# A change to a kernel

A Trainium2 kernel in raw Bass. Each change is traced through the code before it is run; then its result is given, and at the end why.

## The inputs

From the reference program:

~~~python
D_MODEL = 1024
BATCH = 1
SEQ = 256
DEPTH = 4
N_MIXERS = 3
N_MEM = 256
GRID_W = 64
HEAD_DIM = 64
ROPE_THETA = 10000.0
LN_EPS = 1e-5
RMS_EPS = 1e-6
MASK_VALUE = -1e30
FNET_GROUPS = 4
GQA_Q_HEADS = D_MODEL // HEAD_DIM
GQA_KV_HEADS = GQA_Q_HEADS // 4
Q_BLOCK = 128
DIL_PAIRS = ((128, 1), (512, 4), (2048, 16))
DIL_GROUPS = len(DIL_PAIRS)
DIL_HEADS = D_MODEL // HEAD_DIM
DIL_WIDTH = DIL_GROUPS * DIL_HEADS * HEAD_DIM
MEM_HEADS = 4
MEM_WIDTH = MEM_HEADS * HEAD_DIM
BRANCH_WIDTH = D_MODEL
INNER = BRANCH_WIDTH + MEM_WIDTH
TAIL = INNER + MEM_WIDTH
COLS_A = TAIL
COLS_B = GQA_Q_HEADS * HEAD_DIM + 2 * GQA_KV_HEADS * HEAD_DIM + TAIL
COLS_C = 3 * DIL_WIDTH + TAIL
N_LAYERS_A = (DEPTH + 2) // 3
N_LAYERS_B = (DEPTH + 1) // 3
N_LAYERS_C = DEPTH // 3
DEEPNORM_ALPHA = (2.0 * DEPTH) ** 0.25
DEEPNORM_BETA = (8.0 * DEPTH) ** -0.25
DEPTH_2 = 2
CHUNK = 128
D_MIX = D_MODEL
GMLP_HEADS = 4
GMLP_HEAD_DIM = 64
GMLP_W = GMLP_HEADS * GMLP_HEAD_DIM
SSD_HEADS = 6
def setup_inputs(seed=0):
    out = dict(first_inputs(seed))
    for name, value in second_inputs(seed + 1).items():
        if name != "x":
            out[name + "_2"] = value
    return out
def setup_inputs(seed=0):
    import zlib
    import numpy as np
    out = dict(_drawn_inputs(seed))
    spreads = {}
    factors = {'mem': 2.999,
     'w_mem_kv': 2.778,
     'q_norm_g': 8.0,
     'k_norm_g': 8.0,
     'gmlp_v_norm_g_2': 21.351,
     'gmlp_b_s_2': 8.0,
     'ssd_conv_b_2': 2.865,
     'ssd_norm_g_2': 4.023,
     'mla_q_norm_g_2': 8.0,
     'mla_kv_norm_g_2': 8.0,
     'final_norm_g_2': 22.465,
     'norm_mlp_g_2': 2.864}
    for name, (base, spread) in spreads.items():
        noise = np.random.default_rng([zlib.crc32(name.encode()), seed]).standard_normal(out[name].shape)
        drawn = base * np.exp(spread * noise) if base else spread * noise
        out[name] = __import__('jax').numpy.asarray(drawn.astype(out[name].dtype))
    for name, factor in factors.items():
        out[name] = (out[name] * factor).astype(out[name].dtype)
    return out
~~~

## The kernel

This version passes the check below. Parts that the changes do not touch are left out, as marked.

~~~python
from contextlib import ExitStack
import numpy as np
import concourse.bass as bass
from concourse import mybir
F32 = mybir.dt.float32
F32R = mybir.dt.float32r
I32 = mybir.dt.int32
ACT = mybir.ActivationFunctionType
ALU = mybir.AluOpType
AX = mybir.AxisListType
P = 128
S = 256
NB = S // P
D = 1024
# ... lines 15 to 47 left out
RAW_SLOTS = 3
SPLIT_SLOTS = 3
# ... lines 50 to 53 left out
CONST_AT = {}
def constants():
    t = token_order()
    parts = []
    def put(name, a):
# ... lines 59 to 61 left out
        CONST_AT[name] = (sum(x.shape[1] for x in parts), a.shape[1])
        parts.append(a)
    put("ident", np.eye(P))
# ... lines 65 to 80 left out
    put("axial_cos", np.concatenate([rc, cc], 1))
# ... lines 82 to 96 left out
    n_kept = sum(x.shape[1] for x in parts)
# ... lines 98 to 100 left out
    return np.ascontiguousarray(np.concatenate(parts, 1).astype(np.float32)), n_kept
def build(nc, A, out):
    _, n_kept = constants()
    with ExitStack() as ctx:
        def sb(name, shape, dt=F32):
            return ctx.enter_context(nc.sbuf_tensor(name, shape, dt))
        w_raw = sb("w_raw", [P, RAW_SLOTS, UNIT])
        w_hi = sb("w_hi", [P, SPLIT_SLOTS, UNIT], F32R)
        w_lo = sb("w_lo", [P, SPLIT_SLOTS, UNIT], F32R)
# ... lines 110 to 113 left out
        const = sb("const", [P, n_kept])
# ... lines 115 to 119 left out
        mkT = mem_kv[:, 0, :].rearrange("p (a m) -> p a m", a=2)
        mv = mem_kv[:, 1, :].rearrange("p (b n) -> p b n", b=NB)
        N_COL_A, N_COL_B = 80, 106
        col_a = sb("col_a", [P, N_COL_A])
# ... lines 124 to 132 left out
        bank = [ctx.enter_context(nc.psum_tensor(f"bank{i}", [P, 512], F32)) for i in range(8)]
        def K(name):
            at, n = CONST_AT[name]
            return const[:, at:at + n]
        ident = K("ident")
        class Steps:
            def __init__(self, name):
                self.sem = ctx.enter_context(nc.semaphore(name))
# ... lines 141 to 199 left out
        split_hi = Steps("split_hi")
        z_gated = Steps("z_gated")
        state_in = Steps("state_in")
        mixer_out = Steps("mixer_out")
        row_out = Steps("row_out")
        vector_step = Steps("vector_step")
# ... lines 206 to 211 stand in the diff
        rows_b_loaded = ctx.enter_context(nc.semaphore("rows_b_loaded"))
        ws_loaded = ctx.enter_context(nc.semaphore("ws_loaded"))
        gf_loaded = ctx.enter_context(nc.semaphore("gf_loaded"))
        stored = ctx.enter_context(nc.semaphore("stored"))
        units = []
        unit_done = {}
# ... lines 218 to 229 left out
        x_in = view(0, NB, D)
        mem_in = view(4096, NB, D)
        const_once = view(6144, 4 * HALF)
        rows_a = arena[0:N_COL_A, 7300:7300 + P]
# ... lines 234 to 264 left out
        tables_at = CONST_AT["dft_tok"][0]
        decay = const[:, tables_at:tables_at + NB * SSD_H * P].rearrange("p (i t) -> p i t", t=P)
# ... lines 267 to 270 left out
        assert CONST_AT["mla_cos"][0] >= tables_at + NB * SSD_H * P
# ... lines 272 to 284 left out
        def ln_cols(i):
            if i == 0:
                return col_a[:, 0:8], col_a[:, 8:16]
            return col_a[:, 16 + 8 * (i - 1):24 + 8 * (i - 1)], col_a[:, 48 + 8 * (i - 1):56 + 8 * (i - 1)]
# ... lines 289 to 302 left out
        block = ctx.enter_context(nc.Block())
# ... lines 304 to 309 left out
        C_EARLY_GATES = (4, 0, 1, "qm")
        C_PAIRS = [("d", 0, b) for b in range(NB)] + [("d", 1, b) for b in range(NB)] + [("d", 2, b) for b in range(NB)] + [("d", 3, b) for b in range(NB)]
# ... lines 312 to 352 left out
        def _(pe):
            def unit(source):
# ... lines 355 to 357 left out
                slot, (_, kts, n) = u % SPLIT_SLOTS, source
# ... lines 359 to 363 left out
            def hT(k, b=None):
                cols = slice(0, S) if b is None else slice(b * P, (b + 1) * P)
                return h_hi[:, k, cols], h_lo[:, k, cols]
            def rT(k, b=None):
                cols = slice(0, S) if b is None else slice(b * P, (b + 1) * P)
                return r_hi[:, k, cols], r_lo[:, k, cols]
# ... lines 370 to 381 left out
            def feature_major(key, b, source, act, reader=act_read, hidden=None, between=None):
# ... lines 383 to 387 left out
                _, kts, n = source
# ... lines 389 to 401 left out
            def token_major(keys, banks, sources, act, reader=act_read, hidden=None, opened=True, closed=True, between=None):
# ... lines 403 to 408 left out
                for s, source in enumerate(sources):
                    u, w = unit(source)
                    _, kts, n = source
# ... lines 412 to 428 left out
            def transposes(key, b, ins, reader, width=P):
# ... lines 430 to 433 left out
                for n, a in enumerate(ins):
                    i = nc.tensor.transpose(o[0:a.shape[1], n * width:n * width + P], a, ident)
                i.then_inc(product_done.sem, product_done.next(key))
            def hidden_from_rows(L, b0):
                for b in range(NB):
                    for j in range(4):
                        if b == 0:
                            pe.wait_ge(rows_normal.sem, rows_normal.at((L, 0, j // 2)))
                            if b0 + j in left:
                                pe.wait_ge(*left[b0 + j])
                            left[b0 + j] = tiles_read.after((L, "zt", j))
                        elif j < 2:
                            pe.wait_ge(rows_normal_v.sem, rows_normal_v.at(L))
                        else:
                            pe.wait_ge(rows_normal.sem, rows_normal.at((L, 1, 1)))
                        for m in range(2):
                            k = 2 * j + m
                            i = nc.tensor.transpose(bank[b0 + j][:, m * S + b * P:m * S + (b + 1) * P], z[:, b, k * P:(k + 1) * P], ident)
                        if b == NB - 1:
                            i.then_inc(product_done.sem, product_done.next((L, "zt", j)))
            def turn_rows(L, b, js=range(4)):
                for j in js:
# ... lines 456 to 462 left out
                    left[n_b] = (tiles_scaled if b == 0 and j != 1 else tiles_read).after((L, "zt", b, j))
                    for k in (2 * j, 2 * j + 1):
                        i = nc.tensor.transpose(bank[n_b][:, k % 2 * P:(k % 2 + 1) * P], z[:, b, k * P:(k + 1) * P], ident)
                    i.then_inc(product_done.sem, product_done.next((L, "zt", b, j)))
            def turn_last(L, b, js):
                for j in js:
# ... lines 469 to 472 left out
                    if b == 0:
                        if 4 + j in left:
                            pe.wait_ge(*left[4 + j])
                        left[4 + j] = (tiles_scaled if j % 2 else tiles_read).after((L, "zt", j))
                    for m in range(2):
                        k = 2 * j + m
                        i = nc.tensor.transpose(bank[4 + j][:, m * S + b * P:m * S + (b + 1) * P], z[:, b, k * P:(k + 1) * P], ident)
                    if b == 1:
                        i.then_inc(product_done.sem, product_done.next((L, "zt", j)))
            def turn_x(L, j):
                pe.wait_ge(*left[4 + j])
                left[4 + j] = act_read.after(("x", j))
                for b in range(NB):
                    for m in range(2):
                        i = nc.tensor.transpose(bank[4 + j][:, b * S + m * P:b * S + (m + 1) * P], tile_place(j)[:, m * S + b * P:m * S + (b + 1) * P], ident)
# ... lines 488 to 510 left out
            def stream_tiles(L, added, n):
                for j in (2 * n, 2 * n + 1):
                    if 4 + j in left:
                        pe.wait_ge(*left[4 + j])
                    left[4 + j] = tiles_read.after((L, "zt", j))
                    for b in range(NB):
                        pe.wait_ge(dve_read.sem, dve_read.at((*added, n, b)))
                        for m in range(2):
                            k = 2 * j + m
                            i = nc.tensor.transpose(bank[4 + j][:, m * S + b * P:m * S + (b + 1) * P], x[:, b, k * P:(k + 1) * P], ident)
                    i.then_inc(product_done.sem, product_done.next((L, "zt", j)))
# ... lines 522 to 534 left out
            def out_unit(L, i, n, k0, kts, bs=range(NB), turned=None):
                if bs[0] == 0:
                    open_unit[L, n, k0] = unit(rows_of(A["w_out"][i], k0 * P, kts, n * 512, 512))
                u, w = open_unit[L, n, k0]
                for b in bs:
                    for k in range(kts):
                        if n == 0 and b == 0 and k % 2 == 0:
                            pe.wait_ge(r_ready.sem, r_ready.at((L, (k0 + k) // 2)))
                        m = mm3(bank[2 * n + b][:, :], rT(k0 + k, b), [a[:, k, :] for a in w], False, k0 + k == 7)
                        if turned is not None and k == 1:
                            turned(L, 0, (0, 1))
                    if k0 == 4:
                        m.then_inc(product_done.sem, product_done.next((L, "wo", n, b)))
                    elif b == NB - 1:
# ... lines 549 to 554 stand in the diff
                           [mem_in[:, b, k * P:(k + 1) * P] for k in (2 * j, 2 * j + 1) for b in range(NB)], r_ready)
            pe.wait_ge(rows_a_loaded, 16 * ROW_A_DMAS)
# ... lines 557 to 566 stand in the diff
            left[5] = act_read.after(("mem", "v"))
            o = bank[5]
            for b in range(NB):
                for k in range(KT):
# ... lines 571 to 576 stand in the diff
                    pe.wait_ge(rows_b_loaded, 16 * ROW_B_DMAS)
                    if 2 in left:
                        pe.wait_ge(*left[2])
                    left[2] = act_read.after(("cols", "b"))
                    nc.tensor.transpose(bank[2][:, 0:N_COL_B], rows_b, ident[0:N_COL_B, 0:N_COL_B])\
                        .then_inc(product_done.sem, product_done.next(("cols", "b")))
                if kind == "a":
                    w = A["w_in_a"][j]
                    def spectrum():
                        if j == 0:
                            pe.wait_ge(consts_loaded, 32)
# ... lines 588 to 614 left out
                    def pair_scores(q):
                        if q == 0:
                            pe.wait_ge(act_read.sem, act_read.at((L, "qm")))
# ... lines 618 to 621 left out
                        for b in range(NB):
                            for par in range(2):
                                rows = slice(64 * par, 64 * par + 64)
                                i = nc.tensor.matmul(bank[4 + par][:, b * S:(b + 1) * S], qmT[rows, q, b * P:(b + 1) * P], mkT[rows, q, :], start=True, stop=True)
# ... lines 626 to 633 left out
                    def pair_values(q):
# ... lines 635 to 640 left out
                        for k in range(2):
                            for par in range(2):
                                i = nc.tensor.matmul(bank[B_OUT_BANK][64 * par:64 * par + 64, q * S:(q + 1) * S], mv[:, k, (2 * q + par) * DH:(2 * q + par + 1) * DH],
# ... lines 644 to 649 left out
                    feature_major((L, "qm"), A_QM_BANK[j], rows_of(w, 0, KT, INNER, MEM_W), hT, hidden=L if j == 0 else None)
# ... lines 651 to 677 left out
                elif kind == "b":
                    w = A["w_in_b"][0]
# ... lines 680 to 707 left out
                    def pair_scores(q):
                        kind, p = B_PAIRS[q]
                        if q == 0:
                            pe.wait_ge(act_read.sem, act_read.at((L, "qm")))
# ... lines 712 to 718 left out
                        for b in range(NB):
                            for par in range(2):
                                rows = slice(64 * par, 64 * par + 64)
                                qT_, kT_ = (b_qmT[rows, p, :], mkT[rows, p, :]) if kind == "m" else (bqT[rows, p, :], bkT[rows, p // 2, :])
# ... lines 723 to 799 left out
                else:
# ... lines 801 to 848 left out
                    def pair_scores(q):
                        kind, p, b = C_PAIRS[q]
                        if kind == "m":
                            if p == 0:
                                pe.wait_ge(gate_read.sem, gate_read.at((L, "qm")))
# ... lines 854 to 873 left out
                    def pair_turned(q):
                        for par in range(2):
                            pe.wait_ge(probs_scaled.sem, probs_scaled.at((L, q, par)))
                            pr = c_slot(q, par)
                            cols = [b * S + k * P for k in range(2) for b in range(NB)] if C_PAIRS[q][0] == "m" else [k * P for k in range(4)]
# ... lines 879 to 992 left out
            for l in range(2):
# ... lines 994 to 1161 left out
                def mix_out(n, kh, bs=range(NB)):
                    if bs[0] == 0:
                        open_unit[L, n, kh] = unit(rows_of(A["w_out_2"][l], kh * 512, 4, n * 512, 512))
# ... lines 1165 to 1239 left out
                def up(e):
                    for u in range(2):
                        feature_major((L, "up", e, u), (2 * e + u) % 4,
                                      rows_of(A["mlp_w1_2"][l], 0, KT, (2 * e + u) * 256, 256), hT,
                                      hidden=(L, "mlp") if e + u == 0 else None,
                                      between=(lambda: stream_tiles((L, "mlp"), (L, "wo"), 1)) if e + u == 0 else None)
                def down(e):
                    for u in range(2):
                        pe.wait_ge(r_ready.sem, r_ready.at((L, "up", e, u)))
                    for n in range(2):
                        token_major([(L, "dn", n, b) for b in range(NB)], [4 + 2 * n, 5 + 2 * n],
                                    [rows_of(A["mlp_w2_2"][l], e * 512, 4, n * 512, 512)],
# ... lines 1252 to 1260 left out
        def _(sp):
            def load_unit(u):
                source, kts, n = units[u]
                dst = w_raw[:, u % RAW_SLOTS, 0:kts * n].rearrange("p (k n) -> p k n", k=kts)
                if len(source.shape) == 3:
                    sp.dma_start(dst, source).then_inc(w_loaded[u % RAW_SLOTS], 16)
                else:
# ... lines 1268 to 1284 stand in the diff
                a = A[nm]
                flat = a.rearrange("l n -> (l n)") if len(a.shape) == 2 else a.rearrange("l k n -> (l k n)")
                n = flat.shape[0] // P
                sp.dma_start(rows_b[at:at + n, :], flat.rearrange("(k p) -> k p", p=P)).then_inc(rows_b_loaded, 16)
                at += n
            at = 0
            for nm in ("q_norm_g", "k_norm_g", "gmlp_v_norm_g_2", "ssd_dt_bias_2", "ssd_a_log_2", "ssd_d_2"):
                flat = A[nm].rearrange("l n -> (l n)")
                n = flat.shape[0]
                sp.dma_start(row[:, at:at + n], flat.partition_broadcast(P)).then_inc(rows_b_loaded, 16)
                at += n
# ... lines 1296 to 1301 stand in the diff
                        sp.dma_start(ws_raw, A["gmlp_w_s_2"][l].rearrange("h t s -> t h s")).then_inc(ws_loaded, 16)
            sp.wait_ge(product_done.sem, product_done.at(("d1", "co", 1)))
            sp.dma_start(gf, A["final_norm_g_2"].partition_broadcast(P)).then_inc(gf_loaded, 16)
            for b in range(NB):
                sp.wait_ge(row_out.sem, row_out.at(b))
                sp.dma_start(out[0, b * P:(b + 1) * P, :], z[:, b, :]).then_inc(stored, 16)
            sp.wait_ge(stored, 16 * NB)
        @block.gpsimd
        def _(pool):
            at = 0
            for a in (A["ln_in_g"], A["ln_in_b"], A["ln_g"], A["ln_b"]):
# ... lines 1313 to 1317 left out
        def _(act):
            def round_unit(u):
                _, kts, n = units[u]
                act.wait_ge(w_loaded[u % RAW_SLOTS], 16 * sum(len(units[n][0].shape) - 2 for n in range(u % RAW_SLOTS, u + 1, RAW_SLOTS)))
                if u >= SPLIT_SLOTS:
                    act.wait_ge(product_done.sem, product_done.at(unit_done[u - SPLIT_SLOTS]))
                nc.scalar.activation(w_hi[:, u % SPLIT_SLOTS, 0:kts * n], w_raw[:, u % RAW_SLOTS, 0:kts * n], ACT.Copy).then_inc(w_rounded.sem, w_rounded.next(u))
            def round_weights(key, ahead=SPLIT_SLOTS):
                for u in range(w_rounded.made, min(N_UNITS, product_done.unit[key] + 1 + ahead)):
                    round_unit(u)
            def evac(key, dst, src, func=ACT.Copy, scale=1.0, bias=0.0, ahead=SPLIT_SLOTS):
                round_weights(key, ahead)
                act.wait_ge(product_done.sem, product_done.at(key))
                args = {} if func == ACT.Copy else {"bias": bias}
                nc.scalar.activation(dst, src, func, scale=scale, **args).then_inc(act_read.sem, act_read.next(key))
            def flat2(a):
                return a.rearrange("p a b -> p (a b)")
            def hidden_hi(L, nxt, tiles, tiles_there):
                for j in range(4):
                    act.wait_ge(tiles_there.sem, tiles_there.at((L, "zt", j)))
                    nc.scalar.activation(flat2(h_hi[:, 2 * j:2 * j + 2, :]), tiles[:, j % 2, :], ACT.Copy)\
# ... lines 1339 to 1341 left out
            def half_hi(nxt, b, j, there):
                act.wait_ge(there.sem, there.made if there is tiles_scaled else there.at((L, "zt", b, j)))
# ... lines 1344 to 1348 left out
            def spectrum(L, j, g):
                round_weights((L, "f1", g, 0), 1)
# ... lines 1351 to 1354 left out
            def hidden_halves_hi(L, nxt, gain, shift):
                fourier = nxt[0] == "a"
                normal_rows(L, 0, 0)
                for j in (0, 2, 3):
# ... lines 1359 to 1361 left out
                    act.wait_ge(product_done.sem, product_done.at((L, "zt", 0, j)))
# ... lines 1363 to 1366 left out
                    ins.then_inc(tiles_scaled.sem, tiles_scaled.next((L, "zt", 0, j)))
                    half_hi(nxt, 0, j, tiles_scaled)
                    if j == 0:
                        half_hi(nxt, 0, 1, tiles_read)
                        round_weights((L, "zt", 1, 0), 1)
                if fourier:
                    normal_rows(L, 1, 0)
                    normal_rows(L, 1, 1)
                for j in range(4):
                    if fourier:
# ... lines 1377 to 1400 stand in the diff
                    evac(("cols", "b"), col_b[:], bank[2][:, 0:N_COL_B])
                if kind == "a":
                    def pair_exp(q):
                        round_weights((L, "s", q, 1), SPLIT_SLOTS - 1)
                        for par in range(2):
                            act.wait_ge(product_done.sem, product_done.at((L, "s", q, par)))
                            act.wait_ge(row_max.sem, row_max.at((L, q, par)))
# ... lines 1408 to 1412 left out
                    def pair_turned(q):
                        for par in range(2):
                            if q:
                                act.wait_ge(product_done.sem, product_done.at((L, "o", q - 1)))
                            evac((L, "t", q, par), probT[:, par, :], bank[B_TURN_BANK[par]][:, :], ahead=1)
                    def gate_silu(u):
                        round_weights((L, "gate", u), SPLIT_SLOTS - 1)
                        act.wait_ge(product_done.sem, product_done.at((L, "gate", u)))
                        nc.scalar.activation(flat2(gate[:, 2 * u:2 * u + 2, :]), bank[A_GATE_BANK[u]][:, :], ACT.Silu).then_inc(gate_read.sem, gate_read.next((L, "gate", u)))
                        round_weights((L, "gate", u))
                    evac((L, "qm"), flat2(qmT), bank[A_QM_BANK[j]][:, :], scale=0.125)
# ... lines 1424 to 1434 left out
                elif kind == "b":
                    def tokens(c):
                        for b in range(NB):
                            round_weights((L, "p", c, b), 1)
# ... lines 1439 to 1444 left out
                        round_weights((L, "p", c, 1))
                    def turn_q(t0):
                        for t in (t0, t0 + 1):
                            evac((L, "qt", t), flat2(bqT[:, 2 * t:2 * t + 2, :]), bank[B_TURN_BANK[t % 2]][:, :], scale=0.125, ahead=1)
                    def heads(q):
                        if 2 <= q < len(B_PAIRS) + 2:
                            for par in range(2):
                                round_weights((L, "t", q - 2, par), 0)
                                if q >= 3:
                                    act.wait_ge(product_done.sem, product_done.at(b_out_key(L, q - 3)))
                                evac((L, "t", q - 2, par), probT[:, par, :], bank[B_TURN_BANK[par]][:, :], ahead=0)
                        if q < len(B_PAIRS):
                            round_weights((L, "s", q, 1), SPLIT_SLOTS - 1)
# ... lines 1458 to 1468 left out
                    def gate_raw(u, b, func=ACT.Copy):
                        round_weights((L, "gate", u), 1)
                        act.wait_ge(product_done.sem, product_done.at((L, "gate", u)))
                        nc.scalar.activation(flat2(gate[:, 2 * u:2 * u + 2, :]), bank[b][:, :], func).then_inc(gate_read.sem, gate_read.next((L, "gate", u)))
                    def silu(u):
                        act.wait_ge(gate_read.sem, gate_read.at((L, "gate", u + 1)))
                        nc.scalar.activation(flat2(gate[:, 2 * u:2 * u + 4, :]), flat2(gate[:, 2 * u:2 * u + 4, :]), ACT.Silu).then_inc(gate_ready.sem, gate_ready.next((L, u)))
                    tokens(2)
                    tokens(0)
                    evac((L, "qm"), flat2(b_qmT), bank[1][:, :], scale=0.125, ahead=1)
                    heads(0)
                    for t in range(2):
                        evac((L, "kt", t), flat2(bkT[:, 2 * t:2 * t + 2, :]), bank[B_TURN_BANK[t]][:, :], ahead=1)
# ... lines 1482 to 1501 left out
                    round_weights((L, "t", 8, 1))
                    heads(11)
                else:
                    def pair_exp(q):
                        kind, _, _ = C_PAIRS[q]
                        round_weights((L, "s", q, 1), 0)
# ... lines 1508 to 1533 left out
                    def pair_turned(q):
                        round_weights((L, "t", q, 0), 0)
                        for par in range(2):
                            if q:
                                act.wait_ge(product_done.sem, product_done.at(c_out_key(L, q - 1)))
                            evac((L, "t", q, par), probT[:, par, :], bank[C_TURN_BANK[par]][:, :], ahead=0)
                    def turn(c, g):
                        for t in range(2):
                            evac((L, "xt", c, g, t), flat2((ckT if t else cqT)[:, g, 2 * (c % 2):2 * (c % 2) + 2, :]),
                                 bank[C_TURN_BANK[t]][:, :], scale=1.0 if t else 0.125, ahead=1)
                    def heads(*at, turned=None):
                        q = C_STEP.get(at)
                        if q is not None:
                            if q >= 1:
                                pair_turned(q - 1)
                            round_weights((L, "s", q, 1))
                            pair_exp(q)
                        if turned is not None:
                            if q is None:
                                round_weights((L, "xt", *turned, 0), SPLIT_SLOTS - 1)
                            turn(*turned)
                            round_weights((L, "xt", *turned, 1))
                        if q is not None:
                            pair_scaled(q)
                    def gate_raw(u, b):
                        round_weights((L, "gate", u), 1)
                        act.wait_ge(product_done.sem, product_done.at((L, "gate", u)))
                        nc.scalar.activation(flat2(gate[:, 2 * u:2 * u + 2, :]), bank[b][:, :], ACT.Copy)\
# ... lines 1562 to 1580 left out
                    for n, u in enumerate(C_EARLY_GATES):
                        heads("gates", n, turned=(1, 2) if n == 1 else None)
                        if u == "qm":
                            round_weights((L, "qm"), 1)
                            act.wait_ge(product_done.sem, product_done.at((L, "qm")))
                            nc.scalar.activation(flat2(c_qmT), bank[C_BANK["gates", n, 0]][:, :], ACT.Copy, scale=0.125).then_inc(gate_read.sem, gate_read.next((L, "qm")))
# ... lines 1587 to 1590 left out
                    nc.scalar.activation(flat2(gate[:, 8:10, :]), flat2(gate[:, 8:10, :]), ACT.Silu).then_inc(gate_ready.sem, gate_ready.next((L, "early")))
# ... lines 1592 to 1596 left out
                    nc.scalar.activation(flat2(gate[:, 4:6, :]), bank[2][:, :], ACT.Silu).then_inc(gate_read.sem, gate_read.next((L, "gate", 2)))
# ... lines 1598 to 1607 left out
                    nc.scalar.activation(flat2(gate[:, 6:8, :]), flat2(gate[:, 6:8, :]), ACT.Silu).then_inc(gate_ready.sem, gate_ready.next((L, "late")))
# ... lines 1609 to 1611 left out
                else:
# ... lines 1613 to 1616 left out
                    def tile_scaled(j):
                        act.wait_ge(product_done.sem, product_done.at((L, "zt", j)))
# ... lines 1619 to 1622 left out
                        ins.then_inc(tiles_scaled.sem, tiles_scaled.next((L, "zt", j)))
                    def tile_hi(j):
                        there = tiles_scaled if j % 2 else tiles_read
                        act.wait_ge(there.sem, there.at((L, "zt", j)))
# ... lines 1627 to 1640 left out
            def half_squares(L, key, b, n):
                cols = slice(n * 512, (n + 1) * 512)
                row_squares(z[:, b, cols], x[:, b, cols], S_(2 * b + n, 1), (L, key, b, n))
            for l in range(2):
# ... lines 1645 to 1665 left out
                def head_tiles(p):
                    evac((L, "qt", p), flat2(mqT[0:M_QK, 2 * p:2 * p + 2, :]), bank[QT_BANK[p]][0:M_QK, :], scale=float(M_QK) ** -0.5)
                    evac((L, "kt", p), flat2(mkvT[0:M_QK, 2 * p:2 * p + 2, :]), bank[KT_BANK[p]][0:M_QK, :])
# ... lines 1669 to 1680 left out
                def pair_turned(p):
                    for h in (2 * p, 2 * p + 1):
                        if p:
                            act.wait_ge(product_done.sem, product_done.at((L, "o", 0) if p == 1 else (L, "co", 0)))
                        evac((L, "t", h), probT[:, h % 2, 0:384], bank[MLA_TURN_BANK[h % 2]][:, 0:384], ahead=0)
# ... lines 1686 to 1705 left out
                evac((L, "rms"), masked[:, 0, 0:S], bank[RMS_BANK][:, 0:S])
                latents_hi(0)
                latents_hi(1)
                round_weights((L, "xbc", 1))
                latents_hi(2)
                for n in range(2):
                    for b in range(NB):
                        evac((L, "qb", n, b), qtok[:, b, n * 288:(n + 1) * 288], bank[QB_BANK[2 * n + b]][:, 0:288], ahead=2 + n * b)
                for n in range(2):
                    for b in range(NB):
                        key, o = (L, "kv", n, b), bank[KV_BANK[2 * n + b]][:, 0:384].rearrange("p (h d) -> p h d", h=3)
                        round_weights(key, 2 + n * b)
# ... lines 1718 to 1726 left out
                evac((L, "xs", 1), xs[:, 1, :], bank[XS_BANK[1]][:, 0:SSD_W], ahead=2)
# ... lines 1728 to 1735 left out
                evac((L, "st"), st_sb, bank[ST_BANK][:, 0:192])
                act.wait_ge(z_gated.sem, z_gated.at(L))
                for g in range(4):
                    row_squares(split_t[:, 1, 0:192], flat2(y_b)[:, 192 * g:192 * g + 192], S_(496 + g, 1), (L, "y", g))
# ... lines 1740 to 1755 left out
                nc.scalar.activation(flat2(r_hi[:, 0:2, :]), bank[GATING_BANK][:, :], ACT.Copy).then_inc(split_hi.sem, split_hi.next((L, "at")))
# ... lines 1757 to 1760 left out
                round_weights((L, "t", 3))
                act.wait_ge(product_done.sem, product_done.at((L, "co", 0)))
                nc.scalar.activation(flat2(r_hi[:, 5:7, :]), bank[HEAD_BANK[0]][:, :], ACT.Copy).then_inc(split_hi.sem, split_hi.next((L, "co", 0)))
# ... lines 1764 to 1766 left out
                round_weights((L, "co", 1))
                round_weights((L, "wo", 1, 0), SPLIT_SLOTS - 1)
                hidden_hi((L, "mlp"), (L, "mlp"), split_t, tiles_read)
                round_weights((L, "wo", 1, 1))
                for e in range(8):
# ... lines 1772 to 1775 left out
                    for u in range(2):
                        t = (2 * e + u) % 4
                        round_weights((L, "up", e, u))
# ... lines 1779 to 1787 left out
                        nc.scalar.activation(flat2(r_hi[:, t0:t0 + 2, :]), relu, ACT.Square).then_inc(square_hi.sem, square_hi.next((L, "up", e, u)))
            round_weights(("d1", "dn", 1, 1))
# ... lines 1790 to 1794 left out
        def _(dve):
            v = nc.vector
            def weights(key, ahead=SPLIT_SLOTS - 1):
                for u in range(w_split.made, min(N_UNITS, product_done.unit[key] + 1 + ahead)):
                    _, kts, n = units[u]
                    s, m = u % SPLIT_SLOTS, kts * n
                    dve.wait_ge(w_rounded.sem, w_rounded.at(u))
                    v.tensor_tensor(w_lo[:, s, 0:m], w_raw[:, u % RAW_SLOTS, 0:m], w_hi[:, s, 0:m].bitcast(F32), ALU.subtract)\
                        .then_inc(w_split.sem, w_split.next(u))
            def product(key, ahead=SPLIT_SLOTS - 1):
                weights(key, ahead)
                dve.wait_ge(product_done.sem, product_done.at(key))
# ... lines 1807 to 1821 left out
                    stt(t, a, -0.5, t, MUL, MUL)
                    stt(y, t, 1.5, y, ADD, MUL)
            def flat2(a):
                return a.rearrange("p a b -> p (a b)")
            def split(hi, lo, value):
                link(v.tensor_copy(hi, value))
                return v.tensor_tensor(lo, value, hi.bitcast(F32), SUB)
            def split_hidden(L, nxt, b0, gain, shift, js=range(4)):
                for j in range(js[0], js[-1] + 2):
                    if j in js:
                        product((L, "zt", j))
                        if j >= 2:
                            dve.wait_ge(h_ready.sem, h_ready.at((nxt, j - 2)))
                        for m in range(2):
                            k = 2 * j + m
                            src, dst = bank[b0 + j][:, m * S:(m + 1) * S], split_t[:, j % 2, m * S:(m + 1) * S]
                            if shift is None:
                                ins = v.tensor_scalar(dst, src, gain[:, k:k + 1], None, MUL)
                            else:
                                ins = v.tensor_scalar(dst, src, gain[:, k:k + 1], shift[:, k:k + 1], MUL, ADD)
                        ins.then_inc(tiles_read.sem, tiles_read.next((L, "zt", j)))
                    if j - 1 in js:
                        pair = slice(2 * j - 2, 2 * j)
                        dve.wait_ge(tiles_read.sem, tiles_read.at((L, "zt", j - 1)))
                        dve.wait_ge(h_rounded.sem, h_rounded.at((nxt, j - 1)))
                        v.tensor_tensor(flat2(h_lo[:, pair, :]), split_t[:, (j - 1) % 2, :], flat2(h_hi[:, pair, :]).bitcast(F32), SUB)\
# ... lines 1848 to 1851 left out
            def hidden_halves(L, nxt, gain, shift):
                def half_lo(b, j):
                    pair, cols = slice(2 * j, 2 * j + 2), slice(b * P, (b + 1) * P)
                    dve.wait_ge(h_rounded.sem, h_rounded.at((nxt, b, j)))
                    v.tensor_tensor(h_lo[:, pair, cols], tile_slot(j), h_hi[:, pair, cols].bitcast(F32), SUB).then_inc(h_ready.sem, h_ready.next((nxt, b, j)))
                def scaled(b, j):
                    product((L, "zt", b, j), 1)
# ... lines 1859 to 1861 left out
                    ins.then_inc(tiles_read.sem, tiles_read.next((L, "zt", b, j)))
                out_stats(L, 0, 0, SPLIT_SLOTS - 1)
# ... lines 1864 to 1875 left out
                weights((L, "zt", 1, 0), 1)
# ... lines 1877 to 1879 left out
                for j in range(5):
# ... lines 1881 to 1883 left out
                    if j:
                        dve.wait_ge(tiles_read.sem, tiles_read.at((L, "zt", 1, j - 1)))
# ... lines 1886 to 1900 left out
            def out_stats(L, n, b, ahead):
                product((L, "wo", n, b), ahead)
# ... lines 1903 to 1905 left out
            def gated(L, j, key, src, parts=range(3), ahead=SPLIT_SLOTS - 1):
                t, pair = split_t[:, 0, :], slice(2 * j, 2 * j + 2)
                for part in parts:
                    if part == 0:
                        product(key, ahead)
                        v.scalar_tensor_tensor(t, src, 1.0 / ALPHA, flat2(gate[:, pair, :]), MUL, MUL).then_inc(out_read.sem, out_read.next(key))
                    elif part == 1:
                        dve.wait_ge(out_read.sem, out_read.at(key))
                        v.tensor_copy(flat2(r_hi[:, pair, :]), t).then_inc(gated_hi.sem, gated_hi.next((L, j)))
                    else:
                        dve.wait_ge(gated_hi.sem, gated_hi.at((L, j)))
                        v.tensor_tensor(flat2(r_lo[:, pair, :]), t, flat2(r_hi[:, pair, :]).bitcast(F32), SUB).then_inc(r_ready.sem, r_ready.next((L, j)))
                        dve.wait_ge(r_ready.sem, r_ready.made)
            def normalise(i, parts):
                n = len(parts)
                link(v.reciprocal(S_(52 + 2 * (i % PROBS), n), S_(32 + 4 * (i % PROBS), n)))
                return S_(52 + 2 * (i % PROBS), n)
            for j in range(4):
                dve.wait_ge(split_hi.sem, split_hi.at(("mem", j)))
# ... lines 1925 to 1937 stand in the diff
            dve.wait_ge(consts_loaded, 32)
            dve.wait_ge(tables_rounded.sem, tables_rounded.at(0))
            v.tensor_tensor(flat2(dft_lo[:, :, :]), const_once, flat2(dft_hi[:, :, :]).bitcast(F32), SUB).then_inc(tables_split.sem, tables_split.next("lo"))
            for li, (kind, j) in enumerate(LAYERS):
                L = f"{kind}{j}"
                if kind == "a":
                    for g in range(4):
                        product((L, "f1", g, 1), SPLIT_SLOTS - 1 - j)
# ... lines 1946 to 1948 left out
                    if j == 1:
                        weights((L, "qm"), 1)
                    for q in range(2):
                        for par in range(2):
                            product((L, "s", q, par), 1)
# ... lines 1954 to 1962 left out
                            ins.then_inc(probs_normal.sem, probs_normal.next((L, q, par)))
                    weights((L, "gate", 0))
                    for of in (4, 0, 1, 2, 3):
                        key, n_b = ((L, "mo"), B_OUT_BANK) if of == 4 else ((L, "f2", of), A_SPECTRUM_BANK[of])
                        weights(key)
                        dve.wait_ge(gate_read.sem, gate_read.at((L, "gate", of)))
# ... lines 1969 to 1974 stand in the diff
                        gb = g.unsqueeze(1).to_broadcast([P, NB, DH])
                        tt(gcos[:, n, :, :], cos_t, gb, MUL)
                        g4 = g.rearrange("p (h r e) -> p h r e", h=2, r=2)
                        for b in range(NB):
                            s4 = sin_t[:, b, :].rearrange("p (h r e) -> p h r e", h=2, r=2)
                            o4 = gsin[:, n, b, :].rearrange("p (h r e) -> p h r e", h=2, r=2)
                            for r in range(2):
                                tt(o4[:, :, r, :], s4[:, :, r, :], g4[:, :, 1 - r, :], MUL)
                    def norms(at, n, key, src, before=None):
                        for b in range(NB):
                            weights((L, *key, b), 1)
# ... lines 1986 to 1988 left out
                        if before is not None:
                            weights((L, before), 1)
# ... lines 1991 to 2015 left out
                    def pair_max(q):
                        for par in range(2):
                            product((L, "s", q, par), 1)
# ... lines 2019 to 2029 left out
                    def heads_out(q):
# ... lines 2031 to 2034 left out
                        gated(L, q // 2 - 1 if q > 1 else 4, b_out_key(L, q), bank[B_OUT_BANK][:, :], ahead=0)
                    norms(0, 4, ("p", 2), k_sq[:, :, 0, :])
                    for b in range(NB):
                        weights((L, "p", 0, 0), b)
                        rope_k(b)
                    norms(8, 8, ("p", 0), b_sq, "qm")
                    rope_q(0, 0)
                    pair_max(0)
                    weights((L, "s", 0, 1))
# ... lines 2044 to 2046 left out
                    weights((L, "s", 1, 1))
                    pair_normal(1)
                    norms(24, 8, ("p", 1), b_sq)
                    weights((L, "gate", 4), 1)
                    rope_q(1, 0)
                    pair_max(2)
                    weights((L, "s", 2, 1))
                    rope_q(1, 1)
                    for q in range(3, len(B_PAIRS)):
                        pair_normal(q - 1)
                        pair_max(q)
                        weights((L, "s", q, 1))
# ... lines 2059 to 2062 left out
                    weights((L, "t", 8, 1), SPLIT_SLOTS)
                    heads_out(len(B_PAIRS) - 1)
                else:
# ... lines 2066 to 2068 left out
                    def rope(c, g, bs=range(NB)):
                        for b in bs:
                            product((L, "p", c, g, b))
                            if c + g:
                                product((L, "xt", *((c, g - 1) if g else (c - 1, 2)), 1))
# ... lines 2074 to 2094 left out
                    def pair_max(q):
                        kind, _, b = C_PAIRS[q]
                        for par in range(2):
                            sl = 2 * (q % 2) + par
                            product((L, "s", q, par), 1)
# ... lines 2100 to 2102 left out
                            else:
                                if q >= 2:
                                    product((L, "t", q - 2, par), 0)
# ... lines 2106 to 2116 left out
                    def heads_out(j, key):
                        weights(key, 0 if j == 3 else SPLIT_SLOTS - 1)
                        if j == 2:
                            dve.wait_ge(gate_read.sem, gate_read.at((L, "gate", 2)))
                        else:
                            dve.wait_ge(gate_ready.sem, gate_ready.at((L, "late" if j == 3 else "early")))
                        gated(L, j, key, bank[C_OUT_BANK][:, :], ahead=0 if j == 3 else SPLIT_SLOTS - 1)
                    def heads(*at):
                        if at in C_STEP:
# ... lines 2126 to 2128 left out
                            weights((L, "s", q, 1), SPLIT_SLOTS)
# ... lines 2130 to 2163 left out
                else:
# ... lines 2165 to 2174 left out
                    dve.wait_ge(act_read.sem, act_read.at(("cols", "b")))
                    gain, shift = ln_cols(li + 1)
                    for j in (0, 2):
# ... lines 2178 to 2182 left out
                        ins.then_inc(tiles_read.sem, tiles_read.next((L, "zt", j)))
# ... lines 2184 to 2203 left out
            for l in range(2):
# ... lines 2205 to 2343 left out
                def state_rows():
# ... lines 2345 to 2357 left out
                    v.tensor_tensor(yf, yf, flat2(zg), MUL).then_inc(z_gated.sem, z_gated.next(L))
# ... lines 2359 to 2472 left out
                def tile_scaled(j):
# ... lines 2474 to 2479 left out
                    ins.then_inc(tiles_read.sem, tiles_read.next(((L, "mlp"), "zt", j)))
                def tile_lo(j):
                    pair = slice(2 * j, 2 * j + 2)
                    dve.wait_ge(tiles_read.sem, tiles_read.at(((L, "mlp"), "zt", j)))
# ... lines 2484 to 2499 left out
                for e in range(8):
# ... lines 2501 to 2504 left out
                    for u in range(2):
# ... lines 2506 to 2510 left out
                        v.tensor_tensor(flat2(r_lo[:, t0:t0 + 2, :]), f, flat2(r_hi[:, t0:t0 + 2, :]).bitcast(F32), SUB).then_inc(r_ready.sem, r_ready.next((L, "up", e, u)))
# ... lines 2512 to 2538 left out
~~~

## The check

Each version is built for the chip and then run in the instruction-level simulator with its race detector on. The run must end, and the outputs must be finite and agree with the reference within bounds. A version can fail by a data race, a semaphore race, a deadlock, NaN or inf, wrong values, a read of memory that it has not written, or a refusal by the build. The simulator fills memory that was never written with NaN and refuses most reads of bytes that still belong to an earlier tile.

## Change 1, to the kernel above

~~~diff
--- before.py
+++ after.py
@@ -206,6 +206,7 @@
         w_loaded = [ctx.enter_context(nc.semaphore(f"w_loaded{i}")) for i in range(RAW_SLOTS)]
         ident_loaded = ctx.enter_context(nc.semaphore("ident_loaded"))
         consts_loaded = ctx.enter_context(nc.semaphore("consts_loaded"))
+        tables_loaded = ctx.enter_context(nc.semaphore("tables_loaded"))
         x_loaded = ctx.enter_context(nc.semaphore("x_loaded"))
         mem_loaded = ctx.enter_context(nc.semaphore("mem_loaded"))
         rows_a_loaded = ctx.enter_context(nc.semaphore("rows_a_loaded"))
@@ -549,6 +550,8 @@
                         m.then_inc(product_done.sem, product_done.next(("unit", u)))
                 unit_done[u] = (L, "wo", n, NB - 1) if k0 == 4 else ("unit", u)
             pe.wait_ge(ident_loaded, 16)
+            for _ in range(14):
+                nc.tensor.matmul(bank[3][:, 0:P], ident, ident, start=True, stop=True)
             pe.wait_ge(mem_loaded, 16)
             for j in range(4):
                 transposes(("mem", "t", j), 4 + j,
@@ -557,10 +560,11 @@
             left[0] = act_read.after(("cols", "a"))
             nc.tensor.transpose(bank[0][:, 0:N_COL_A], rows_a, ident[0:N_COL_A, 0:N_COL_A])\
                 .then_inc(product_done.sem, product_done.next(("cols", "a")))
+            for _ in range(6):
+                nc.tensor.matmul(bank[3][:, :], ident, mem_in[:, 0, 0:512], start=True, stop=True)
             for j in range(4):
                 pe.wait_ge(r_ready.sem, r_ready.at(("mem", "t", j)))
             feature_major(("mem", "k"), 4, rows_of(A["w_mem_kv"], 0, KT, 0, MEM_W), rT)
-            hidden_from_rows("in", 0)
             u, w = unit(rows_of(A["w_mem_kv"], 0, KT, MEM_W, MEM_W))
             if 5 in left:
                 pe.wait_ge(*left[5])
@@ -571,6 +575,7 @@
                     i = mm3(o[:, b * MEM_W:(b + 1) * MEM_W], rT(k, b), [a[:, k, :] for a in w], k == 0, k == KT - 1)
             i.then_inc(product_done.sem, product_done.next(("mem", "v")))
             unit_done[u] = ("mem", "v")
+            hidden_from_rows("in", 0)
             for li, (kind, j) in enumerate(LAYERS):
                 L = f"{kind}{j}"
                 if li == 1:
@@ -1268,17 +1273,17 @@
                     for part in range(2):
                         sp.dma_start(dst[:, :, part * n // 2:(part + 1) * n // 2], source[:, :, part, :]).then_inc(w_loaded[u % RAW_SLOTS], 16)
             sp.dma_start(const[:, 0:P], A["const"][:, 0:P]).then_inc(ident_loaded, 16)
+            sp.dma_start(mem_in, A["mem"][0].rearrange("(b p) d -> p b d", p=P)).then_inc(mem_loaded, 16)
             load_unit(0)
-            sp.dma_start(mem_in, A["mem"][0].rearrange("(b p) d -> p b d", p=P)).then_inc(mem_loaded, 16)
             xv = A["x"][0].rearrange("(c b a) d -> a b c d", a=4, b=4)
             for a in range(4):
-                for b in range(4):
-                    p0 = (a % 2) * 64 + b * 16
-                    sp.dma_start(x_in[p0:p0 + 16, a // 2, :], xv[a, b]).then_inc(x_loaded, 16)
+                p0 = (a % 2) * 64
+                sp.dma_start(x_in[p0:p0 + 64, a // 2, :].rearrange("(b c) d -> b c d", b=4), xv[a]).then_inc(x_loaded, 16)
             load_unit(1)
             load_unit(2)
             sp.dma_start(const_once, A["const"][:, n_kept:]).then_inc(consts_loaded, 16)
-            sp.dma_start(const[:, P:], A["const"][:, P:n_kept]).then_inc(consts_loaded, 16)
+            late = CONST_AT["axial_cos"][0]
+            sp.dma_start(const[:, P:late], A["const"][:, P:late]).then_inc(consts_loaded, 16)
             at = 0
             for nm in ("norm_mix_g_2", "norm_mlp_g_2", "ssd_conv_w_2", "ssd_conv_b_2", "mla_q_norm_g_2", "mla_kv_norm_g_2",
                        "ssd_norm_g_2", "gmlp_b_s_2"):
@@ -1296,6 +1301,8 @@
             for u in range(RAW_SLOTS, N_UNITS):
                 sp.wait_ge(w_split.sem, w_split.at(u - RAW_SLOTS))
                 load_unit(u)
+                if u == 2 * RAW_SLOTS:
+                    sp.dma_start(const[:, late:], A["const"][:, late:n_kept]).then_inc(tables_loaded, 16)
                 for l, key in enumerate((("c0", "wo", 1, 1), ("d0", "wst"))):
                     if u == product_done.unit[key] + RAW_SLOTS + 1:
                         sp.wait_ge(product_done.sem, product_done.at(key))
@@ -1377,24 +1384,27 @@
                         for g in ((0, 1), (2,), (3,), ())[j]:
                             spectrum(nxt, 1, g)
                     half_hi(nxt, 1, j, tiles_read)
-            round_unit(0)
             for j in range(4):
                 act.wait_ge(product_done.sem, product_done.at(("mem", "t", j)))
                 nc.scalar.activation(flat2(r_hi[:, 2 * j:2 * j + 2, :]), bank[4 + j][:, :], ACT.Copy).then_inc(split_hi.sem, split_hi.next(("mem", j)))
+            round_unit(0)
+            evac(("cols", "a"), col_a[:], bank[0][:, 0:N_COL_A], ahead=0)
             round_unit(1)
-            evac(("cols", "a"), col_a[:], bank[0][:, 0:N_COL_A])
-            act.wait_ge(x_loaded, 256)
+            act.wait_ge(x_loaded, 64)
             for b, n in BY_SCALAR:
+                if b == 1:
+                    round_unit(2)
                 act.wait_ge(row_stats.sem, row_stats.at(("in", b)))
                 nc.scalar.activation(z[:, b, n * 512:(n + 1) * 512], x_in[:, b, n * 512:(n + 1) * 512], ACT.Identity,
                                      scale=S_(8 + b, 1), bias=S_(10 + b, 1)).then_inc(rows_normal.sem, rows_normal.next(("in", b, n)))
+            evac(("mem", "k"), flat2(mkT[:, :, :]), bank[4][:, :], ahead=0)
+            evac(("mem", "v"), flat2(mv[:, :, :]), bank[5][:, :], ahead=0)
             hidden_hi("in", "a0", split_t, tiles_read)
             act.wait_ge(ident_loaded, 16)
             act.wait_ge(consts_loaded, 32)
             nc.scalar.activation(flat2(dft_hi[:, :, :]), const_once, ACT.Copy)
             nc.scalar.activation(ident_r[:], ident, ACT.Copy).then_inc(tables_rounded.sem, tables_rounded.next(0))
-            evac(("mem", "k"), flat2(mkT[:, :, :]), bank[4][:, :])
-            evac(("mem", "v"), flat2(mv[:, :, :]), bank[5][:, :])
+            round_weights(("a0", "qm"), 1)
             for li, (kind, j) in enumerate(LAYERS):
                 L = f"{kind}{j}"
                 if li == 1:
@@ -1925,13 +1935,15 @@
                 v.tensor_tensor(flat2(r_lo[:, 2 * j:2 * j + 2, :]), bank[4 + j][:, :], flat2(r_hi[:, 2 * j:2 * j + 2, :]).bitcast(F32), SUB)\
                     .then_inc(r_ready.sem, r_ready.next(("mem", "t", j)))
             weights(("mem", "k"), 0)
-            dve.wait_ge(x_loaded, 256)
+            dve.wait_ge(x_loaded, 64)
             for b in range(NB):
                 for n in range(2):
                     link(v.bn_stats(S_(128 + 12 * b + 6 * n, 6), x_in[:, b, n * 512:(n + 1) * 512]))
+                if b == 1:
+                    weights(("mem", "v"), 0)
                 row_norm("in", b)
             normal_half("in", x_in[:, 1, 0:512])
-            weights(("mem", "v"), 0)
+            weights(("a0", "qm"), 0)
             dve.wait_ge(act_read.sem, act_read.at(("cols", "a")))
             split_hidden("in", "a0", 0, *ln_cols(0))
             weights(("a0", "qm"))
@@ -1969,6 +1981,7 @@
                         gated(L, of, key, bank[n_b][:, :], ahead=1)
                 elif kind == "b":
                     dve.wait_ge(rows_b_loaded, 16 * ROW_B_DMAS)
+                    dve.wait_ge(tables_loaded, 16)
                     for n, g in enumerate((q_gain, k_gain)):
                         cos_t = K("axial_cos").rearrange("p (b d) -> p b d", b=NB)
                         sin_t = K("axial_sin").rearrange("p (b d) -> p b d", b=NB)
~~~

### Trace

1. The diff, hunk by hunk.
   - A new semaphore `tables_loaded`.
   - PE: 14 matmuls `ident` by `ident` into `bank[3][:, 0:P]` after `ident_loaded`.
   - PE: 6 matmuls into `bank[3]` from `mem_in[:, 0, 0:512]`. `hidden_from_rows("in", 0)` moves from before the opening of the `("mem", "v")` unit to after its product.
   - SP: `mem_in` is loaded before unit 0. `x` goes in 4 DMAs instead of 16. `const` is cut at `axial_cos`.
   - SP: `const[:, late:]` is loaded after unit 6.
   - ACT: `round_unit(0)`, `(1)` and `(2)` are placed by hand. The evacuations of cols a, mem k and mem v get `ahead=0`, and the last two move before `hidden_hi`. `round_weights(("a0", "qm"), 1)` follows the tables.
   - DVE: the x wait becomes 64, `weights(("mem", "v"), 0)` moves into the loop, and `weights(("a0", "qm"), 0)` precedes `split_hidden`.
   - DVE, layer b: `tables_loaded` is waited on at 16.

2. Warm-up matmuls. Can they race? `ident` is covered by `pe.wait_ge(ident_loaded, 16)` and `mem_in` by `pe.wait_ge(mem_loaded, 16)`. Each output is at most 512 fp32, one bank. The next printed writer of `bank[3]` is the transpose in `hidden_from_rows`, also on PE. The Trainium skill states that matmuls start and complete in program order. No printed reader takes bank 3 before those transposes signal. This closes.

3. x DMAs. For a = 0..3, p0 = 0, 64, 0, 64 and the second index is a//2 = 0, 0, 1, 1. Each covers 64 partitions viewed as 4 by 16 on dim 0, so four DMAs cover all 128 partitions of both blocks. Four times 16 is 64, which both ACT and DVE wait for in full. The view splits the partition dim into (b, c); the skill warns that an SBUF-side DMA pattern whose later dim steps partitions is misaddressed on the chip. Whether the check models or refuses this is not settled by the printed lines, so it stays a possible fault.

4. Late tables. Who reads them first? The printed reader is DVE in layer b, `K("axial_cos")`, after `dve.wait_ge(tables_loaded, 16)`. The DMA is issued after `load_unit(6)`, which waits for the split of unit 3, and layer a0 consumes that unit. `const[:, P:late]` still makes `consts_loaded` reach 32. The order of names before `axial_cos` is left out; the decay overlay runs from `dft_tok` up to at most `mla_cos`, which fits the DFT table lying in front. No failure shows here.

5. Unit numbering on PE. `unit(...)` is called in this order: mem k is unit 0, mem v is unit 1, a0 qm is unit 2. The helpers run to `product_done.unit[key] + 1 + ahead`, so `weights(("mem", "k"), 0)` covers unit 0 and `weights(("mem", "v"), 0)` covers units 0 and 1. The key therefore carries the index of the latest opened unit: 0 for mem k, 1 for mem v, and -1 for cols a, which precedes any unit. The definition in `Steps` is left out, but the old code agrees. Its ("in","zt",j) came after mem k and carried 0, so DVE needed units 0..2. Its ACT did `evac(("cols", "a"), ...)` with ahead 3, rounding up to -1+1+3 = 3, units 0..2, before `hidden_hi`.

6. What does the move do to ("in","zt",j)? These keys are now made after unit 1 is opened, with nothing opened between mem v and them, so they carry 1. `split_hidden` calls `product((L, "zt", j))` with the default `ahead=SPLIT_SLOTS - 1`, which is 2. `product` first calls `weights`, whose range ends at 1+1+2 = 4. The added `weights(("a0", "qm"), 0)` has already brought `w_split.made` to 2+1+0 = 3. So at j = 0 the loop runs u = 3 and executes `dve.wait_ge(w_rounded.sem, w_rounded.at(3))` before the tile is read.

7. Who rounds unit 3, and when? ACT in its new order:
   - `round_unit(0)`.
   - cols a with ahead 0: range(1, 0), nothing.
   - `round_unit(1)`.
   - `round_unit(2)` when b is 1.
   - mem k with ahead 0: range(3, 1), nothing.
   - mem v with ahead 0: range(3, 2), nothing.
   - `hidden_hi("in", "a0", split_t, tiles_read)`.

   Unit 3 is rounded by `round_weights(("a0", "qm"), 1)`, range(3, 4), after `hidden_hi` and the table copies.

8. Does `hidden_hi` get past without DVE? Its first line at j = 0 is `act.wait_ge(tiles_there.sem, tiles_there.at((L, "zt", j)))` with `tiles_there = tiles_read`. That increment is on the `ins` in `split_hidden` at j = 0, issued on DVE after `product(("in", "zt", 0))`. DVE is held in that call on unit 3's rounding. ACT waits for DVE's `tiles_read`, and DVE waits for ACT's `w_rounded` at unit 3. Both queues are in order, so neither moves. No other printed line rounds unit 3 earlier.

9. Could another numbering break the cycle? If the key held the count of opened units instead, the added `weights(("a0", "qm"), 0)` would itself ask for unit 3 before `split_hidden`, and the cycle stays. A smaller numbering would leave mem k's `weights(..., 0)` covering nothing, against its evident purpose.

10. Before that point, does anything fail first? ACT waits for the mem products: PE needs units 0 and 1 split. DVE does unit 0 after the r_lo loop, and unit 1 inside the b = 1 trip, after ACT's `round_unit(1)`. ACT's `round_unit(2)` needs only its load. ACT's normal rows wait for `row_stats`, which comes from DVE. PE then makes mem k, mem v and the "in" transposes, whose `left[0]` wait is met by the cols a evacuation. All reach the cycle of step 8.

11. Weighing. The wait on unit 3's rounding crossed with `tiles_read` of ("in","zt",0) is met on every schedule, early in the run. The partition-splitting x view is a lesser possibility that could surface at build or as bad values. The forecast is a hang between ACT and DVE.

Verdict before the run: it deadlocks (chance of passing: 6 in 100).

### Result

The version was refused by the build.

~~~text
AssertionError: Cannot rearrange SBTensorHandle or PSumTensorHandle across different partitions
  line 2550, in kernel: build(nc, aps, out)
  line 1265, in build: @block.sync
  line 1281, in _: sp.dma_start(x_in[p0:p0 + 64, a // 2, :].rearrange("(b c) d -> b c d", b=4), xv[a]).then_inc(x_loaded, 16)
~~~

## Trying a fix

Step 3 left this open; the build settles it. Line 1281 rearranges `x_in[p0:p0 + 64, a // 2, :]` by `"(b c) d -> b c d"`, which splits 64 partitions into 4 by 16, and the message forbids a rearrange across partitions. The source cannot be merged instead: b steps 4 tokens and c steps 16. A repair needs 16 partitions on dim 0 if each slice is to take one whole token step of the source. Both blocks can share a DMA, since a is 2h + r and h is the block: 8 DMAs, still fewer than 16, make both waits 128. The refusal also hides step 8's cycle over unit 3. Moving `round_weights(("a0", "qm"), 1)` before `hidden_hi` supplies that rounding; it needs only the mem k product and the load.

~~~diff
--- before.py
+++ after.py
@@ -1276,8 +1276,9 @@
             sp.dma_start(mem_in, A["mem"][0].rearrange("(b p) d -> p b d", p=P)).then_inc(mem_loaded, 16)
             load_unit(0)
-            xv = A["x"][0].rearrange("(c b a) d -> a b c d", a=4, b=4)
-            for a in range(4):
-                p0 = (a % 2) * 64
-                sp.dma_start(x_in[p0:p0 + 64, a // 2, :].rearrange("(b c) d -> b c d", b=4), xv[a]).then_inc(x_loaded, 16)
+            xv = A["x"][0].rearrange("(c b h r) d -> r b c h d", b=4, h=2, r=2)
+            for r in range(2):
+                for b in range(4):
+                    p0 = r * 64 + b * 16
+                    sp.dma_start(x_in[p0:p0 + 16, :, :], xv[r, b]).then_inc(x_loaded, 16)
             load_unit(1)
             load_unit(2)
@@ -1391,5 +1392,5 @@
             evac(("cols", "a"), col_a[:], bank[0][:, 0:N_COL_A], ahead=0)
             round_unit(1)
-            act.wait_ge(x_loaded, 64)
+            act.wait_ge(x_loaded, 128)
             for b, n in BY_SCALAR:
                 if b == 1:
@@ -1400,4 +1401,5 @@
             evac(("mem", "k"), flat2(mkT[:, :, :]), bank[4][:, :], ahead=0)
             evac(("mem", "v"), flat2(mv[:, :, :]), bank[5][:, :], ahead=0)
+            round_weights(("a0", "qm"), 1)
             hidden_hi("in", "a0", split_t, tiles_read)
             act.wait_ge(ident_loaded, 16)
@@ -1405,5 +1407,4 @@
             nc.scalar.activation(flat2(dft_hi[:, :, :]), const_once, ACT.Copy)
             nc.scalar.activation(ident_r[:], ident, ACT.Copy).then_inc(tables_rounded.sem, tables_rounded.next(0))
-            round_weights(("a0", "qm"), 1)
             for li, (kind, j) in enumerate(LAYERS):
                 L = f"{kind}{j}"
@@ -1936,5 +1937,5 @@
                     .then_inc(r_ready.sem, r_ready.next(("mem", "t", j)))
             weights(("mem", "k"), 0)
-            dve.wait_ge(x_loaded, 64)
+            dve.wait_ge(x_loaded, 128)
             for b in range(NB):
                 for n in range(2):
~~~

Eight pairs (r, b) each fill 16 partitions of both blocks, 8 times 16 gives 128, and every token keeps its old place. Unit 3 is now rounded after the mem k product and before ACT waits for `tiles_read`, so the cycle of step 8 should open. The remaining risk lies in left-out lines: an earlier reader of the late constants, or a reuse of the arena or of bank 3 that the new order exposes. A pass is likely. Chance of passing: 77 in 100.

The patched version passed the check.

The run confirms that the mended x loads build and that the whole version passes; it was not run on a chip. The patch cures the refusal. It keeps 8 DMAs of the intended 4, and ACT now rounds unit 3 before `hidden_hi`; that move was not tested alone. A smaller `ahead` in `product((L, "zt", j))` is another place to open the cycle. "A repair needs 16 partitions on dim 0" is too strong: slices of other sizes would serve too.

## Why change 1 failed

The rule comes from the builder: `rearrange` on an `SBTensorHandle` or `PSumTensorHandle`, as the message puts it, may not go across partitions, as a split of the partition dim does, and it asserts while the program is being built, at the first trip, a = 0. The Trainium skill's DMA page says that such a pattern builds and runs but mis-addresses; this builder refuses the view first. Before the change, each destination was a 16-row slice that needed no rearrangement.

The trace in hindsight. Step 3 stopped short. It described the view correctly, with "splits the partition dim into (b, c)", and then left it as "not settled by the printed lines" and "a possible fault". Step 11 went wrong: it forecast a hang and ranked this fault below it, although a refusal by the build is met before any hang. The expression itself was a warning: `(b c)` is dim 0 of `x_in[p0:p0 + 64, a // 2, :]`, whereas the printed on-chip rearranges keep `p` intact.

Steps 6 to 8 found a cycle between `w_rounded.at(3)` and `tiles_read` for ("in","zt",0). It was not run in the failing version, because no program was built. The numbers recount correctly: 1 + 1 + 2 = 4 makes DVE ask for unit 3, which ACT there rounds only after `hidden_hi`. The patched version rounds unit 3 before `hidden_hi`, so it does not have the cycle. The cycle is likely a real second fault, but the lines of `Steps` that number the keys are left out and no run showed it.

To carry over. When a change merges DMAs by reshaping an SBUF slice, check whether the `rearrange` goes across partitions, as a split of the partition dim does: this builder refuses that outright, and such a refusal ranks ahead of any fault that needs a run.
